# A change to a kernel

A Trainium2 kernel in raw Bass. Each change is traced through the code before it is run; then its result is given, and at the end why.

## The inputs

From the reference program:

~~~python
D_MODEL = 1024
BATCH = 1
SEQ = 256
DEPTH = 2
MEM_LEN = 256
N_EVEN = (DEPTH + 1) // 2
N_ODD = DEPTH // 2
MIX_WIDTH = D_MODEL
A_WIDTH = MIX_WIDTH // 2
A_CONV = 3
B_WIDTH = MIX_WIDTH - A_WIDTH
POOL_WINDOWS = (2, 4, 8, 16)
B_GROUP = B_WIDTH // len(POOL_WINDOWS)
IN_COLS = 3 * A_WIDTH + B_WIDTH
C_CONV = 31
XATTN_HEADS = 4
XATTN_HEAD_DIM = D_MODEL // XATTN_HEADS
D_FF = ((8 * D_MODEL // 3 + 255) // 256) * 256
N_EXPERTS = 8
TOP_K = 2
D_FF_EXPERT = 7 * D_MODEL // 2
EPS = 1e-6
HEAD_DIM = 64
ROPE_DIM = HEAD_DIM // 4
ROPE_THETA = 500000.0
NORM_EPS = 1e-6
NEG_INF = -1e30
FORCE_SCORE = 1e6
MOBA_HEADS = D_MODEL // (2 * HEAD_DIM)
MOBA_BLOCK = 256
MOBA_TOPK = 3
MOBA_QCHUNK = 32
DIFF_HEADS = D_MODEL // (4 * HEAD_DIM)
DIFF_VDIM = 2 * HEAD_DIM
DIFF_QCHUNK = 128
MOBA_W = MOBA_HEADS * HEAD_DIM
DIFF_QK_W = DIFF_HEADS * 2 * HEAD_DIM
DIFF_V_W = DIFF_HEADS * DIFF_VDIM
EVEN_IN = 3 * MOBA_W + 2 * DIFF_QK_W + DIFF_V_W
EVEN_MIX = MOBA_W + DIFF_V_W
def setup_inputs(seed=0):
    out = dict(first_inputs(seed))
    for name, value in second_inputs(seed + 1).items():
        if name != "x":
            out[name + "_2"] = value
    return out
def setup_inputs(seed=0):
    import zlib
    import numpy as np
    out = dict(_drawn_inputs(seed))
    spreads = {}
    factors = {'ev_pool_scale': 3.487,
     'od_ln_g': 2.895,
     'od_ln_b': 3.144,
     'xa_norm': 8.0,
     'xa_norm_mem': 3.671,
     'norm1_g_2': 8.0,
     'norm2_g_2': 4.464,
     'final_g_2': 8.281,
     'ev_lambda_2': 8.0,
     'ev_subln_g_2': 8.0,
     'od_cmp_pos_2': 5.312,
     'od_cmp_b1_2': 52.304,
     'od_cmp_b2_2': 64.0,
     'moe_bg_2': 8.0,
     'moe_be_2': 8.0}
    for name, (base, spread) in spreads.items():
        noise = np.random.default_rng([zlib.crc32(name.encode()), seed]).standard_normal(out[name].shape)
        drawn = base * np.exp(spread * noise) if base else spread * noise
        out[name] = jnp.asarray(drawn.astype(out[name].dtype))
    for name, factor in factors.items():
        out[name] = (out[name] * factor).astype(out[name].dtype)
    return out
~~~

## The kernel

This version passes the check below. Parts that the changes do not touch are left out, as marked.

~~~python
from contextlib import ExitStack
import concourse.bass as bass
import numpy as np
from concourse import mybir
F32 = mybir.dt.float32
I32 = mybir.dt.int32
BF16 = mybir.dt.bfloat16
ALU = mybir.AluOpType
ACT = mybir.ActivationFunctionType
AX = mybir.AxisListType
P = 128
T = 256
TC = T // P
D = 1024
KD = D // P
# ... lines 16 to 23 left out
E2, E2_FF = 16, 256
EG, EPG = 4, 4
HD = 64
MOBA_H, DIFF_H, NSA_H, NSA_KV = 8, 4, 16, 4
# ... lines 28 to 38 left out
def _lay(**parts):
    at = 0
    for name, n in parts.items():
        CONST[name] = (at, n)
        at += n
# ... lines 44 to 50 stand in the diff
HP, QP = P // 2, P // 4
CAPS = [3 * QP if i < PAIRED else HP for i in range(E1)]
# ... lines 53 to 58 left out
GROUP_CAP = 3 * QP
DEAL = 4
GROUP_CAPS = [GROUP_CAP, GROUP_CAP, HP, HP]
GROUP_MOST = [T, T // 2, T // 3, T // 4]
GROUP_MORE = [(g, at, min(P, n - at + 1 & ~1)) for g, (n, cap) in enumerate(zip(GROUP_MOST, GROUP_CAPS)) for at in range(cap, n, P)]
def shape_constants():
    c = np.zeros((P, NCONST), np.float32)
    def put(name, a):
        at, n = CONST[name]
        c[:, at:at + n] = np.asarray(a, np.float32).reshape(P, n)
    p = np.arange(P)
    pos = (np.arange(TC)[None, :] * P + p[:, None])
# ... lines 71 to 76 stand in the diff
    for m in range(P):
        if m % HD < half:
# ... lines 79 to 81 left out
    put("rot", rot)
    for b in range(2):
        put(f"dup{b}", (p[:, None] == p[None, :] % HD + HD * b))
    inv = (np.float32(THETA) ** (-np.arange(0, ROPE, 2, dtype=np.float32) / np.float32(ROPE))).astype(np.float32)
    ang = (np.arange(T, dtype=np.float32)[:, None] * inv[None, :]).astype(np.float32)
# ... lines 87 to 140 left out
        self.b, self.n, self.freed, self.before = b, n, freed, before
# ... lines 142 to 149 left out
def stacked_blocks_kernel(nc, A, consts_dram, counts_dram, slots_dram, out):
    with ExitStack() as ctx:
        def sb(name, shape, dt=F32):
            return ctx.enter_context(nc.sbuf_tensor(name, shape, dt))[:]
# ... lines 154 to 157 left out
        xn = sb("xn", [P, KD, T])
        memT = sb("memT", [P, KD, T])
# ... lines 160 to 167 left out
        ones = sb("ones", [P, P])
        mean_of = sb("mean_of", [P, P])
        roots = sb("roots", [P, 3, 2 * DIFF_H])
# ... lines 171 to 175 left out
        router2 = sb("router2", [P, 2, KD, EG + E2])
        gate_w = sb("gate_w", [P, KD, 3 * NSA_H])
        cmp_w2 = sb("cmp_w2", [P, 2, CMP_F // P, HD])
        rowbias = sb("rowbias", [1, 2, EG + E2])
        b2v = sb("b2v", [1, HD])
        lamrow = sb("lamrow", [1, 4, HD])
        lam = sb("lam", [P, 8])
# ... lines 183 to 188 stand in the diff
        gates = sb("gates", [P, TC, 3 * NSA_H])
        mx = sb("mx", [P, 4, TC])
# ... lines 191 to 219 left out
        PBUF = 4
# ... lines 221 to 240 left out
        slot_no, earlier, token_no = (slot_const[:, 0:T], slot_const[:, T:T + P], slot_const[:, T + P:SLOT_BASE])
# ... lines 242 to 263 left out
        x_group = [xn[:, :, i * GROUP_CAP:(i + 1) * GROUP_CAP] for i in range(2)]
        x_group.append(memT.rearrange("p k t -> p (k t)")[:, D + T:].rearrange("p (k n) -> p k n", k=KD))
        x_group.append(zf[:, at_z + 5 * EG:at_z + 5 * EG + KD * GROUP_CAP].rearrange("p (k n) -> p k n", k=KD))
# ... lines 267 to 272 left out
        g_ith = kT[:, 7, 24:24 + EG * EG].rearrange("p (i g) -> p i g", i=EG)
        g_prod = kT[:, 7, 176:176 + TC * EG * EG].rearrange("p (c i g) -> p c i g", c=TC, i=EG)
# ... lines 275 to 280 stand in the diff
        def ada_acc(a):
            home = sq.rearrange("p k t -> p (k t)") if a.in_sq else att
            return home[:, a.i % 2 * WBLK:(a.i % 2 + 1) * WBLK]
        mixed = xn
        PSB = [ctx.enter_context(nc.psum_tensor(f"bank{b}", [P, 512], F32))[:] for b in range(8)]
        def con(name):
            at, n = CONST[name]
            return const[:, at:at + n]
# ... lines 289 to 297 left out
        bank_full = [sem(f"bank_full{b}") for b in range(8)]
        bank_free = [sem(f"bank_free{b}") for b in range(8)]
# ... lines 300 to 317 left out
        root_ready = sem("root_ready")
# ... lines 319 to 350 left out
        xtok_ready = sem("xtok_ready")
        gather_ready = sem("gather_ready")
        gathered = sem("gathered")
# ... lines 354 to 377 left out
        logits_copied = sem("logits_copied")
# ... lines 379 to 394 left out
        def fill(b, freed=None):
# ... lines 396 to 403 left out
        def fill_turn(freed=None):
            turn_at[0] = (turn_at[0] + 1) % 4
            return fill(turn_at[0], freed)
# ... lines 407 to 435 left out
        def col_load(W, at, n=WBLK, to=0):
            src = W[:, at:at + n].rearrange("(k p) n -> p k n", p=P)
            return lambda b: (kblk(b)[:, :, to:to + n], src)
        def row_load(W, at, n=WBLK, to=0):
# ... lines 440 to 467 left out
        def linear(W, c0, n, done, beside=None, starts=None):
# ... lines 469 to 480 left out
        def token_linear(W, c0, n, done, beside=None):
# ... lines 482 to 493 left out
        def root_of(st, freed, bank=None):
# ... lines 495 to 499 left out
        def norm(h_at, to_xn=True, shifted=False, freed=None, bank=None):
            st = Stage()
            st.h, st.raw = h_at, None
            st.sq = count(sq_ready, 4)
            st.xn = count(xn_ready, KD) if to_xn else None
            st.scaled = count(scaled_ready, KD) if shifted else None
            if freed is None:
                freed = (scaled_ready, st.scaled + KD) if shifted else (xn_ready, st.xn + KD)
            root_of(st, freed, bank)
            sum_of(st)
            return st
# ... lines 511 to 515 left out
        def column_norm(h_at, raw, bank=None):
            st = Stage()
            st.h, st.sq, st.xn, st.scaled = h_at, count(sq_ready, 4), None, None
            root_of(st, (var_ready, counted(var_ready) + 1), bank)
            st.sum, st.added = count(sum_ready, 1), 0
            st.raw, st.raws = raw, count(raw_ready, 4)
            return st
        def raw_units(st, units, banks):
            st.raw_units = [(b, u, [f, fill(bank, f.freed)]) for (b, u, f), bank in zip(units, banks)]
            b, u, fills = st.raw_units[-1]
# ... lines 526 to 693 left out
        def cross(l, h_at, kv, beside, beside_out=None):
# ... lines 695 to 747 left out
        route1.fill = fill_turn()
        route1.n, route1.comb = count(route_ready, 1), counted(comb_ready)
        route1.step, route1.turn = count(route_step, 2), count(logits_copied, 1)
# ... lines 751 to 774 left out
        def four_fills(sem):
            return [fill_turn((sem, count(sem, 1) + 1)) for _ in range(4)]
# ... lines 777 to 809 left out
        twin.sq, twin.xn, twin.scaled = count(sq_ready, 4), count(xn_ready, KD), count(scaled_ready, KD)
        twin.spread = count(spread_ready, 1)
        root_of(twin, (evened, counted(evened) + 2))
        twin.again = fill_turn((h_ready, twin.h + 4))
        count(h_ready, 4)
# ... lines 815 to 821 stand in the diff
            st.xtok = four_fills(xtok_ready)
            r.xtok = counted(xtok_ready)
            r.sort_fill = fill_turn()
            r.slots, r.sort, r.most = count(slots_landed, 16), count(sort_ready, 1), count(most_ready, 1)
            r.take = count(gather_ready, 2)
            st.groups, st.steps, st.blocks_begin = [], [], len(blocks)
            st.sg, st.before, st.paired, st.width = counted(sg_ready), [], False, GROUP_CAP
            st.gather = four_fills(gathered) + four_fills(gathered)
            r.weights_fill, r.weights = fill_turn((weights_ready, count(weights_ready, 1) + 1)), counted(weights_ready)
            r.comb = counted(comb_ready)
            r.pos_fills = [fill_turn((comb_ready, count(comb_ready, 1) + 1)) for _ in range(EG // 2)]
# ... lines 833 to 903 left out
        def rope_linear(W, c0, n, raw=None):
# ... lines 905 to 955 left out
        od2.norm = norm(moe2[0].h, shifted=True, freed=(evened, counted(evened) + 2))
# ... lines 957 to 977 left out
        for st in od2.kv:
# ... lines 979 to 998 left out
        for i, st in enumerate(od2.cmp):
# ... lines 1000 to 1019 left out
        for i, st in enumerate(od2.cmp):
# ... lines 1021 to 1066 left out
        def _(sp):
# ... lines 1068 to 1113 left out
            for st in moe2:
# ... lines 1115 to 1128 left out
                with sp.If(sp.value_load(most2[0:1, st.l:st.l + 1], min_val=0, max_val=T) > GROUP_CAP):
                    for b in blocks[at - SLOTS:at]:
                        released(b)
                    for m, (g, at_slot, w) in enumerate(GROUP_MORE):
                        of = sp.value_load(order2[0:1, st.l * EG + g:st.l * EG + g + 1], min_val=0, max_val=EG - 1)
# ... lines 1134 to 1162 left out
        def _(pe):
            def open_bank(f):
                if f.before is not None:
                    pe.wait_ge(*f.before.freed)
                return PSB[f.b]
# ... lines 1168 to 1181 left out
            def shifted_unit(st, i, ready=None, middle=None):
                b, u, fills = st.raw_units[i]
# ... lines 1184 to 1196 left out
            def raws(st):
                return lambda k: pe.wait_ge(raw_ready, st.raws + k // 2 + 1)
# ... lines 1199 to 1232 left out
            def normed(st):
                return lambda k: pe.wait_ge(xn_ready, st.xn + k + 1)
# ... lines 1235 to 1252 left out
            def pe_mean_squares(st, n=10):
                if n:
                    busy(st.idle, n)
                pe.wait_ge(sum_ready, st.sum + 1)
                ps = open_bank(st.fill)
                for c in range(TC):
                    for j in range(2):
                        mm = nc.tensor.matmul(ps[:, c:c + 1], sq[:, j, c * P:(c + 1) * P], mean_of[:, 0:1],
                                              start=j == 0, stop=j == 1)
                mm.then_inc(bank_full[st.fill.b], 1)
# ... lines 1263 to 1268 left out
            def pe_norm(st, n=10):
                pe_mean_squares(st, n)
                pe_roots(st)
                busy(st.idle, 4 if st.scaled is not None else 2)
# ... lines 1273 to 1390 left out
            def pe_memory_kv(st, of=None):
                def ready(k):
# ... lines 1393 to 1413 left out
            def gate_up(x, of=None):
                landed(x.gate)
                landed(x.up)
                for j, f in enumerate(x.units):
                    ps = open_bank(f)
                    src = xn if of is None or j >= 2 else of.raw
                    ready = None if of is None else {0: raws(of), 2: normed(of)}.get(j)
# ... lines 1421 to 1657 left out
            def scatter_slots(st, ready):
                for f in st.y:
                    pe.wait_ge(*f.freed)
                pe.wait_ge(scatter_ready, ready)
# ... lines 1662 to 1681 left out
            def ada_sums(adas):
                for a in adas:
                    pe.wait_ge(ada_ready, a.n + 1)
                    ps = open_bank(a.fill)
# ... lines 1686 to 1698 stand in the diff
                for c in range(TC):
                    mm = nc.tensor.transpose(PSB[st.fill.b][:, T + c * n:T + (c + 1) * n], logit_rows[0:n, c * P:(c + 1) * P],
                                             ident[0:n, 0:n])
                mm.then_inc(logits_turned, 1)
            def pe_spread(fills, x):
                for u, f in enumerate(fills):
# ... lines 1705 to 1710 left out
            def tokens_by_row(fills, route, n, x=xn):
                for i, f in enumerate(fills):
                    if i == 1:
                        turn_logits(route, n)
                    ps = open_bank(f)
                    for k in range(4):
                        mm = nc.tensor.transpose(ps[:, k * P:(k + 1) * P],
                                                 x[:, i % 2 * 4 + k, i // 2 * P:(i // 2 + 1) * P], ident)
                    mm.then_inc(bank_full[f.b], 1)
            def count_tokens(st, chosen, n):
# ... lines 1721 to 1723 left out
                for i, parts in enumerate(([(earlier, 0)], [(ones[:], 0), (earlier, 1)], [(ones[:], 0), (ones[:], 1)])):
                    for m, (w, c) in enumerate(parts):
                        mm = nc.tensor.matmul(ps[:, i * n:(i + 1) * n], w, chosen[:, c, :],
# ... lines 1727 to 1736 stand in the diff
                pe.wait_ge(gather_ready, r.take + 1)
                for k, f in enumerate(st.gather):
                    ps = open_bank(f)
                    for c in range(TC):
                        mm = nc.tensor.matmul(ps[:, 0:EG * GROUP_CAP].rearrange("p (g n) -> p g n", g=EG),
                                              xn_tok[:, c, k * P:(k + 1) * P], g_take[:, :, c, 0:GROUP_CAP],
# ... lines 1743 to 1783 left out
            def pe_excess(st):
                l = st.l
                done, copied, made = excess_product[l], excess_copied[l], excess_made[l]
                pe.wait_ge(most_ready, st.route.most + 1)
# ... lines 1788 to 1953 left out
            pe.wait_ge(xtok_ready, 4)
# ... lines 1955 to 1998 left out
            def twin_spread():
                pe.wait_ge(root_ready, twin.root + 1)
# ... lines 2001 to 2004 left out
            shifted_unit(twin, 0, raws(twin), twin_means)
            twin_turn()
            shifted_unit(twin, 1, None, twin_spread)
            pe_linear(r[1], xn, normed(twin))
            rotate(r[0], 0)
            pe_linear(r[2], xn, None)
# ... lines 2011 to 2016 stand in the diff
            rotate(r[2], 8)
            scores, rest = pe_maps(ev2.att)
# ... lines 2019 to 2036 left out
            pe.wait_ge(root_ready, ev2.heads.root + 1)
# ... lines 2038 to 2095 left out
                        mm = nc.tensor.matmul(ps[:, at:at + QP], part_hid[:, i, o, fc * P:(fc + 1) * P], con("fold"),
                                              start=True, stop=True)
# ... lines 2098 to 2156 left out
        def _(act):
            def full(f):
                act.wait_ge(bank_full[f.b], f.n)
                return PSB[f.b]
# ... lines 2161 to 2165 left out
            def root(st, n=TC):
                act.wait_ge(var_ready, st.var + 1)
                nc.scalar.activation(roots[:, 1, 0:n], roots[:, 0, 0:n], ACT.Sqrt).then_inc(std_ready, 1)
            def shift_rows(st, shift):
                for k in range(KD):
                    act.wait_ge(scaled_ready, st.scaled + k + 1)
                    nc.scalar.activation(xn[:, k, :], xn[:, k, :], ACT.Identity, bias=shift(k)).then_inc(xn_ready, 1)
            def copy_unit(st, dst, i, scale=None, of=None):
                b, u, f = st.units[i]
                d = dst(i)
                if of is not None and i < 2:
                    act.wait_ge(evened, of.even + i + 1)
# ... lines 2178 to 2180 left out
                if scale is None:
                    nc.scalar.copy(d, ps).then_inc(f.freed[0], 1)
                else:
                    nc.scalar.activation(d, ps, ACT.Copy, scale=scale).then_inc(f.freed[0], 1)
            def copy_shifted(st, to, scale=1.0):
                for i, (b, u, fills) in enumerate(st.raw_units):
                    act.wait_ge(evened, st.even + i + 1)
                    for c, f in enumerate(fills):
                        ins = nc.scalar.activation(to[:, 2 * i + c, :], full(f)[:, 0:T], ACT.Identity, scale=scale,
                                                   bias=shift_out[:, i, c:c + 1])
                    ins.then_inc(fills[0].freed[0], 1)
# ... lines 2192 to 2198 left out
            def act_attention(st, q_unit):
                def exps(j):
                    act.wait_ge(score_ready, st.score + j.i + 1)
                    p = p_att[:, j.i % PBUF]
                    for c in range(TC):
                        ins = nc.scalar.activation(p[:, c, 0:j.W], p[:, c, 0:j.W], ACT.Exp,
                                                   bias=mx[:, j.i % PBUF, c:c + 1], accum_out=den[:, j.i % PBUF, c:c + 1])
# ... lines 2206 to 2213 left out
                def output(j):
                    if j.last:
# ... lines 2216 to 2220 left out
                        nc.scalar.copy(dst, ps).then_inc(mix_ready, 1)
# ... lines 2222 to 2235 left out
            def act_maps(st):
                units = st.units
                def exps(u):
                    for half, f in enumerate(u.late_fill):
                        act.wait_ge(score_ready, st.score + 3 * u.i + half + 1)
                        for s in range(2):
                            at = 4 + 2 * half + s
                            ins = nc.scalar.activation(u.late[half][:, s, :], PSB[f.b][:, s * T:(s + 1) * T], ACT.Exp,
                                                       bias=u.less[:, at:at + 1], accum_out=u.mass[:, at:at + 1])
# ... lines 2245 to 2247 left out
                def turned(u):
                    for r, f in enumerate(u.turn):
                        nc.scalar.copy(u.pT[:, r * 2 * T:(r + 1) * 2 * T], full(f)).then_inc(probT_ready, 1)
                def output(u):
# ... lines 2252 to 2255 left out
                    nc.scalar.copy(dst, ps).then_inc(mix_ready, 1)
# ... lines 2257 to 2278 left out
            def act_gates(units, first=0, last=None, w=T, of=None):
                for i in range(first, len(units) if last is None else last):
                    if of is not None and i < 2:
                        act.wait_ge(evened, of.even + i + 1)
# ... lines 2283 to 2286 left out
            def act_turned(st, x, paired=None):
# ... lines 2288 to 2292 left out
                nc.scalar.copy(hid[:, x.c % 2, :, 0:w], ps[:, 0:HC * at].rearrange("p (j t) -> p j t", j=HC)[:, :, 0:w])\
                    .then_inc(bank_free[x.turn.b], 1)
# ... lines 2295 to 2302 left out
            def copy_places(st, w):
                nc.scalar.copy(scatter[0:w, :], full(st.place)[0:w, 0:T]).then_inc(scatter_ready, 1)
            def act_doubles(st):
                for d, x in enumerate(st.doubles):
# ... lines 2307 to 2314 left out
                    else:
# ... lines 2316 to 2318 left out
                        if x.up_part is not None:
                            act.wait_ge(*x.two.tile[2])
                            act.wait_ge(*x.two.tile[3])
                            nc.scalar.copy(y_upper, PSB[x.two.fill.b][HP:P, :]).then_inc(up_parted, 1)
# ... lines 2323 to 2327 left out
            def copy_triple_y(st):
                y0, y1 = st.y
                full(y0)
                nc.scalar.copy(y_slot[0:3 * QP, 0:512], PSB[y0.b][0:3 * QP, :])
                nc.scalar.copy(y_slot[HP:3 * QP, 512:D], PSB[y0.b][3 * QP:P, :]).then_inc(y_ready, 1)
                nc.scalar.copy(y_upper, full(y1)[HP:P, :]).then_inc(y_halved, 1)
            def act_gathered(st):
                for i, f in enumerate(st.gather):
                    nc.scalar.copy(xn[:, 2 * i:2 * i + 2, 0:st.width],
                                   full(f).rearrange("p (c t) -> p c t", c=2)[:, :, 0:st.width]).then_inc(gathered, 1)
            def act_spread(fills):
# ... lines 2339 to 2354 stand in the diff
            def act_route(st, *parts):
                act.wait_ge(route_step, st.step + 1)
# ... lines 2357 to 2359 left out
            def copy_group_y(x):
                if x.paired:
                    nc.scalar.copy(y_slot[:, 0:512], full(x.y[0])).then_inc(y_ready, 1)
                else:
                    copy_triple_y(x)
# ... lines 2365 to 2380 stand in the diff
                    c0, c1 = x.c
                    if prev is not None:
# ... lines 2383 to 2408 left out
            def act_excess(st):
                l = st.l
                done, copied, made = excess_product[l], excess_copied[l], excess_made[l]
                act.wait_ge(most_ready, st.route.most + 1)
# ... lines 2413 to 2421 stand in the diff
                            nc.scalar.activation(gate_lower[0][0:w, :], PSB[0][0:w, :], ACT.Silu).then_inc(copied, 1)
                            act.wait_ge(done, 9 * m + 4 + 3 * n)
                            nc.scalar.copy(hid[:, 0, :, 0:w], PSB[2].rearrange("p (j t) -> p j t", j=HC)[:, :, 0:w])\
                                .then_inc(copied, 1)
                        act.wait_ge(done, 9 * m + 8)
                        for half in range(2):
                            ins = nc.scalar.copy(y_slot[0:w, half * 512:(half + 1) * 512], PSB[4 + half][0:w, :])
# ... lines 2429 to 2468 left out
            for i in range(4):
# ... lines 2470 to 2475 left out
                for c in range(2):
                    nc.scalar.activation(sg[:, c, :], PSB[f.b][:, c * T:(c + 1) * T], ACT.Sigmoid,
                                         bias=col("od_pw1_b", KD + 2 * i + c)).then_inc(sg_ready, 1)
# ... lines 2479 to 2496 left out
            for st in moe1:
# ... lines 2498 to 2502 left out
                if st.paired:
                    nc.scalar.copy(y_slot[:, 0:512], full(st.y[0])).then_inc(y_ready, 1)
# ... lines 2505 to 2508 left out
            with act.If(act.value_load(order[0:1, E1:E1 + 1], min_val=0, max_val=T) > CAPS[0]):
                for m, (rank, at, w) in enumerate(MORE):
# ... lines 2511 to 2515 left out
                    nc.scalar.copy(scatter[0:w, :], PSB[6][0:w, 0:T]).then_inc(more_placed, 1)
# ... lines 2517 to 2521 left out
                    for half in range(2):
                        act.wait_ge(more_full, m * PER + 4 + HC * N1 + half + 1)
                        nc.scalar.copy(y_slot[0:w, half * 512:(half + 1) * 512], PSB[4 + half][0:w, :]).then_inc(more_y, 1)
# ... lines 2525 to 2527 left out
            nc.scalar.copy(rstd[0:2, :], PSB[twin.fill.b][0:2, T:2 * T]).then_inc(twin_copied, 1)
# ... lines 2529 to 2531 left out
            nc.scalar.activation(lam[0:1, 4:6], lam[0:1, 2:4], ACT.Exp).then_inc(lam_step, 1)
# ... lines 2533 to 2554 left out
            for i, st in enumerate(od2.kv):
# ... lines 2556 to 2558 left out
                for b, c, f in st.vu:
                    nc.scalar.copy(vtok[:, c, i * KW:(i + 1) * KW], full(f)[:, 0:KW]).then_inc(proj_ready, 1)
# ... lines 2561 to 2568 left out
            for i, st in enumerate(od2.cmp):
                for o, f in enumerate(st.pfills):
                    nc.scalar.copy(part_hid[:, i, o, :], full(f)[:, 0:CMP_F]).then_inc(cmp_ready, 1)
            for i, st in enumerate(od2.cmp):
                ps = full(st.hfill)
                for fc in range(CMP_F // P):
                    src, bias = ps[:, 2 * fc * QP:2 * (fc + 1) * QP], col("od_cmp_b1_2", 2 * i + fc)
# ... lines 2576 to 2584 left out
            for i, st in enumerate(od2.cmp):
                ps = full(st.ofill)
                if i == 0:
                    for hb in range(2):
                        half = slice(hb * HD, (hb + 1) * HD)
                        nc.scalar.activation(kcmp[half, :, :, hb, :].rearrange("p c o n -> p o c n"),
                                             ps[half, 0:2 * QP].rearrange("p (o c n) -> p o c n", o=2, c=2),
                                             ACT.Identity, bias=col("cmp_b2k", 0)[half]).then_inc(cmp_ready, 1)
                else:
                    for e in range(2):
                        nc.scalar.activation(vcmp[:, :, e, :], ps[:, 0:2 * HD].rearrange("p (c d) -> p c d", c=2),
                                             ACT.Identity, scale=con("rowhalf")[:, e:e + 1]).then_inc(cmp_ready, 1)
            flat_cmp = p_cmp.rearrange("p c h n -> p (c h n)")
            nc.scalar.copy(flat_cmp, full(od2.by_block)).then_inc(blockwise_ready, 1)
# ... lines 2599 to 2603 left out
            def turned_compressed():
                nc.scalar.copy(pT_cmp.rearrange("p h t -> p (h t)"), full(od2.att.second)).then_inc(csoft_ready, 1)
# ... lines 2606 to 2609 left out
            act.wait_ge(root_ready, final2.root + 1)
            for half in range(2):
                nc.scalar.activation(x_tok[:, 0, half * 512:(half + 1) * 512], full(out_fills[2 * half]), ACT.Copy,
                                     scale=roots[:, 1, 0:1]).then_inc(rows_out[0], 1)
# ... lines 2614 to 2617 left out
        def _(dve):
            steps = [0]
            def step(ins):
                steps[0] += 1
                ins.then_inc(vector_step, 1)
                return steps[0]
            def after(n):
                dve.wait_ge(vector_step, n)
            def chain(ins):
                after(step(ins))
            def full(f):
                dve.wait_ge(bank_full[f.b], f.n)
                return PSB[f.b]
# ... lines 2631 to 2634 left out
            def inv_root(st, n=TC, scale=1.0):
                nc.vector.tensor_scalar(roots[:, 0, 0:n], full(st.fill)[:, 0:n], scale, EPS, ALU.mult, ALU.add)\
                    .then_inc(var_ready, 1)
                mend_root(st, n)
            def mend_root(st, n):
# ... lines 2640 to 2644 left out
                nc.vector.scalar_tensor_tensor(y, a, 1.5, y, ALU.add, ALU.mult).then_inc(root_ready, 1)
# ... lines 2646 to 2689 left out
            def normalise_raw(st, first):
                add_squares(st)
                root = root_rows(st)
                chain(nc.vector.tensor_copy(rstd, root))
                even(first)
                dve.wait_ge(raw_ready, st.raws + 4)
                for u in range(4):
                    at = slice(2 * u, 2 * u + 2)
                    nc.vector.tensor_tensor(xn[:, at, :], st.raw[:, at, :], twice(root), ALU.mult).then_inc(xn_ready, 2)
                dve.wait_ge(xn_ready, st.xn + KD)
            def normalise(st, g, shifted=False, given=None, rooted=False, then=None):
                if rooted:
                    dve.wait_ge(spread_ready, st.spread + 1)
                    root = PSB[st.fill.b][:, T:2 * T]
                else:
                    add_squares(st)
                    root = root_rows(st)
                if given is not None:
                    dve.wait_ge(*given)
                dve.wait_ge(h_ready, st.h)
                for k in range(KD):
                    nc.vector.scalar_tensor_tensor(xn[:, k, :], h[:, k, :], g(k), root, ALU.mult, ALU.mult)\
                        .then_inc(scaled_ready if shifted else xn_ready, 1)
                if then is not None:
                    then(root)
                dve.wait_ge(xn_ready, st.xn + KD)
# ... lines 2716 to 2744 left out
            def dve_attention(st, beside):
                def scores(j):
# ... lines 2747 to 2754 left out
                    ins.then_inc(bank_free[j.s_fill.b], 1)
# ... lines 2756 to 2838 left out
            def gated(st, s):
                x, w = st.steps[s], st.width
                if s >= 2:
                    dve.wait_ge(*st.steps[s - 2].used)
                elif st.before is not None:
                    dve.wait_ge(*st.before)
                for j, f in enumerate(x.units):
# ... lines 2846 to 2848 left out
                    nc.vector.tensor_tensor(hj, sg[:, (x.at + j) % 2, 0:w], ps[:, T:T + w], ALU.mult)\
                        .then_inc(bank_free[f.b], 1)
# ... lines 2851 to 2872 left out
            def triple_first(st, x, weights=None):
# ... lines 2874 to 2876 left out
                tile_product(to[HP:3 * QP, :], c0, x.one, slice(3 * QP, P), 3, weights=weights)\
                    .then_inc(bank_free[x.one.fill.b], 1)
# ... lines 2879 to 2889 left out
            def triple_third(st, x, weights=None):
# ... lines 2891 to 2893 left out
                tile_product(to[HP:3 * QP, :], c1, x.three, slice(QP, HP), 1, weights=weights)\
                    .then_inc(bank_free[x.two.fill.b], 1)
# ... lines 2896 to 2918 left out
            def ada_columns(adas):
                for a in adas:
# ... lines 2921 to 2923 left out
                    nc.vector.tensor_reduce(to, full(a.fill).rearrange("p (j n) -> p j n", n=P), AX.X, ALU.add)\
                        .then_inc(bank_free[a.fill.b], 1)
# ... lines 2926 to 2967 left out
            def dve_route1(st, of):
# ... lines 2969 to 2971 left out
                dve.wait_ge(root_ready, of.root + 1)
                nc.vector.tensor_tensor(v, PSB[f.b][:, T:T + TC * E1].rearrange("p (c n) -> p c n", c=TC),
                                        roots[:, 1, 0:TC].unsqueeze(2).to_broadcast([P, TC, E1]), ALU.mult)\
                    .then_inc(bank_free[f.b], 1)
# ... lines 2976 to 2980 left out
                dve.wait_ge(route_step, st.step + 2)
# ... lines 2982 to 2984 left out
                nc.vector.tensor_copy(kT[:, 7, 0:(TC + 1) * E1], full(f)[:, 0:(TC + 1) * E1]).then_inc(bank_free[f.b], 1)
# ... lines 2986 to 2988 left out
                take_slots(0, CAPS[0], of=first_slot).then_inc(gather_ready, 1)
# ... lines 2990 to 3000 left out
                for src, dst in ((slot_of, slot), (comb[:, :, 0:E1], weight)):
                    for c in range(TC):
                        chain(nc.vector.tensor_tensor(prod, is_ith, src[:, c, :].unsqueeze(1).to_broadcast([P, E1, E1]),
# ... lines 3004 to 3007 left out
                chain(nc.vector.tensor_tensor(prod, is_ith, n_tokens.unsqueeze(1).to_broadcast([P, E1, E1]), ALU.mult))
                chain(nc.vector.tensor_reduce(load_of, prod, AX.X, ALU.add))
# ... lines 3010 to 3022 stand in the diff
                v = flat(5, TC * EG, EPG)
                mg, me = mred[:, 0:TC], mred[:, TC:TC + TC * EG]
                pick(gl, EG, TC, rg, con("before4"))
                nc.vector.tensor_scalar(chosen, rg, 1.0, None, ALU.is_lt).then_inc(route_ready, 1)
                chain(nc.vector.tensor_copy(flat(5, TC, E2), el))
# ... lines 3028 to 3032 left out
                nc.vector.tensor_copy(kT[:, 7, 0:(TC + 1) * EG], full(f)[:, 0:(TC + 1) * EG]).then_inc(bank_free[f.b], 1)
# ... lines 3034 to 3045 left out
                nc.vector.tensor_copy(order2[0:1, layer * EG:(layer + 1) * EG], g_order[0:1]).then_inc(order_ready, 1)
# ... lines 3047 to 3058 left out
                takes(0, GROUP_CAP).then_inc(gather_ready, 1)
# ... lines 3060 to 3062 left out
                dve.wait_ge(route_step, st.step + 2)
                chain(nc.vector.tensor_reduce(mg, eg, AX.X, ALU.add))
                chain(nc.vector.reciprocal(mg, mg))
                chain(nc.vector.tensor_tensor(rg, chosen, mg.unsqueeze(2).to_broadcast([P, TC, EG]), ALU.mult))
                chain(top2(ee, re_, EPG, TC * EG, me, ee))
                gw = flat(2, TC * EG, 1).to_broadcast([P, TC * EG, EPG])
# ... lines 3069 to 3071 left out
                chain(nc.vector.tensor_tensor(ranked, g_ith, g_tokens.unsqueeze(1).to_broadcast(square), ALU.mult))
                chain(nc.vector.tensor_reduce(g_load, ranked, AX.X, ALU.add))
                chain(nc.vector.tensor_scalar(g_load[:, EG - 1:], g_load[:, EG - 1:], float(GROUP_CAP - GROUP_CAPS[-1]), None, ALU.add))
                chain(nc.vector.tensor_reduce(g_most[0:1], g_load[0:1], AX.X, ALU.max))
# ... lines 3076 to 3083 stand in the diff
                dve.wait_ge(weights_ready, r.weights)
                def place_group(x):
# ... lines 3086 to 3088 left out
                def add_group(x):
                    dve.wait_ge(h_ready, x.h)
                    add_chunks(x.out, lambda k: mod[:, l, 5, k:k + 1], ALU.mult)
# ... lines 3092 to 3129 left out
            def dve_excess(st):
                l = st.l
                done, copied, made = excess_product[l], excess_copied[l], excess_made[l]
                dve.wait_ge(most_ready, st.route.most + 1)
# ... lines 3134 to 3161 left out
            def rotary(st, at_chunk, tmp=rot_tmp):
                for i, f in enumerate(st.rots):
                    x = z[:, at_chunk + 2 * i:at_chunk + 2 * i + 2, :]
                    nc.vector.tensor_tensor(tmp, full(f).rearrange("p (c t) -> p c t", c=2), twice(con("sin")),
                                            ALU.mult).then_inc(bank_free[f.b], 1)
# ... lines 3167 to 3220 left out
            root = PSB[norm_mem.fill.b][:, T:2 * T]
            for u in range(4):
                mp = memT[:, 2 * u:2 * u + 2, :]
                nc.vector.tensor_tensor(mp, mp, twice(root), ALU.mult).then_inc(mem_scaled, 1)
# ... lines 3225 to 3297 left out
            root = root_rows(conv)
            for k in range(KD):
                nc.vector.scalar_tensor_tensor(conv_y[:, k, :], conv_y[:, k, :], col("od_ln_g", k), root,
# ... lines 3301 to 3303 left out
            add_squares(norm_moe)
            inv_root(norm_moe)
# ... lines 3306 to 3311 stand in the diff
            chain(nc.vector.scalar_tensor_tensor(twin_mean[:, :, 1], g, 1.0 / D, g, ALU.mult, ALU.mult))
            for st in moe1:
# ... lines 3314 to 3356 left out
            nc.vector.tensor_reduce(lam[0:1, 2:4], prod, AX.X, ALU.add).then_inc(lam_step, 1)
            dve.wait_ge(lam_step, 2)
            for i in range(2):
                last = step(nc.vector.tensor_tensor(lam[0:1, 6 + i:7 + i], lam[0:1, 5:6], lam[0:1, 4:5], ALU.subtract))
            after(last)
            nc.vector.tensor_scalar(lam[0:1, 6:8], lam[0:1, 6:8], -LAMBDA0, None, ALU.add).then_inc(lam_ready, 1)
            ev2_tmp = att[:, 8 * T:10 * T].rearrange("p (c t) -> p c t", c=2)
# ... lines 3364 to 3370 stand in the diff
            scores(ev2.att.units[0])
            probs(ev2.att.units[0])
# ... lines 3373 to 3378 left out
            inv_root(ev2.heads, 2 * DIFF_H, D / P)
# ... lines 3380 to 3407 left out
                last = step(nc.vector.tensor_scalar(g0, g0, con("cmprow")[:, c:c + 1], None, ALU.mult))
# ... lines 3409 to 3440 left out
            dve.wait_ge(root_ready, final2.root + 1)
            for half in range(2):
                nc.vector.tensor_scalar(x_tok[:, 1, half * 512:(half + 1) * 512], full(out_fills[2 * half + 1]),
                                        roots[:, 1, 1:2], None, ALU.mult).then_inc(rows_out[1], 1)
# ... lines 3445 to 3470 left out
~~~

## The check

Each version is built for the chip and then run in the instruction-level simulator with its race detector on. The run must end, and the outputs must be finite and agree with the reference within bounds. A version can fail by a data race, a semaphore race, a deadlock, NaN or inf, wrong values, a read of memory that it has not written, or a refusal by the build. The simulator fills memory that was never written with NaN and refuses most reads of bytes that still belong to an earlier tile. The race detector takes semaphore waits and drains, with what follows from them, as order. Queue order serves between TensorE's matmuls and transposes, except in the row-tile case below; on another engine it does not order a compute instruction's write after an earlier compute instruction's read, whatever the distance. It also counts as data races, when nothing orders them, two engines on one PSUM bank and 32-partition quadrant, reads included; two matmuls from different row tiles of one tiling mode into one bank and quadrant; and two Pool instructions in which different Q7 cores both read or both write the same 16 partitions, the cores being counted from each operand's start partition. A wait on an engine's compute instruction covers its earlier compute instructions. Most reads of SBUF or PSUM bytes last written under another tensor's name are refused, padding included.

## Change 1, to the kernel above

~~~diff
--- before.py
+++ after.py
@@ -44,7 +44,7 @@
     return at
 NCMP_PAD = 16
 NCONST = _lay(ident=P, causal=P, rot=P, dup0=P, dup1=P, cos=T, sin=T, cmpmask=TC * NCMP_PAD,
-              cmprow=TC, before8=64, before4=16, fold=P // 4, rowhalf=2)
+              cmprow=TC, before8=64, before4=16, fold=P // 4, rowhalf=2, quads=P // 4, of_quad=4)
 TOP = 2
 MOST = [T] + [min(T, TOP * T // i) for i in range(1, E1)]
 PAIRED = 5
@@ -71,6 +71,8 @@
     put("ident", np.eye(P))
     put("causal", np.where(p[None, :] <= p[:, None], 0.0, NEG))
     put("fold", p[:, None] % (P // 4) == np.arange(P // 4)[None, :])
+    put("quads", p[:, None] // DEAL == np.arange(P // 4)[None, :])
+    put("of_quad", p[:, None] % DEAL == np.arange(DEAL)[None, :])
     put("rowhalf", p[:, None] // NCMP_PAD % 2 == np.arange(2)[None, :])
     rot = np.zeros((P, P))
     half = ROPE // 2
@@ -183,6 +185,8 @@
         cs = sb("cs", [P, KD])
         mod = sb("mod", [P, 2, 6, KD])
         scol = sb("scol", [P, 2, 2, KD])
+        shift_dealt = sb("shift_dealt", [P, 2, KD])
+        route_shift = sb("route_shift", [P, EG + E2])
         logit = sb("logit", [P, TC, EG + E2])
         rt = sb("rt", [P, 6, TC, 16])
         comb = sb("comb", [P, TC, E2])
@@ -275,6 +279,7 @@
         g_order, g_load = kT[:, 7, 232:232 + EG], kT[:, 7, 236:236 + EG]
         comb_by = kT[:, 7, 224:224 + TC * EPG].rearrange("p (c n) -> p c n", c=TC)
         order_f = kT[:, 7, 128:128 + E1 + 1]
+        shift_parts = rt[:, 4:6].rearrange("p i c n -> p (i c n)").rearrange("p (b l k r) -> p b l k r", b=4, l=2, r=DEAL)
         raw_shifted = att[:, 0:KD * (T + 2)].rearrange("p (k t) -> p k t", k=KD)
         def flat(i, g, n):
             return rt[:, i].rearrange("p c n -> p (c n)")[:, 0:g * n].rearrange("p (g n) -> p g n", g=g)
@@ -815,7 +820,8 @@
         def experts(l, h_at):
             st = Stage()
             st.l = l
-            st.norm = norm(h_at, shifted=True)
+            st.norm = column_norm(h_at, memT)
+            st.norm.g = lambda k: scol[:, l, 1, k:k + 1]
             st.route = r = Stage()
             r.fill = fill_turn()
             r.n, r.step, r.turn = count(route_ready, 1), count(route_step, 2), count(logits_copied, 1)
@@ -1686,13 +1692,11 @@
                     for j in range(WBLK // P):
                         mm = nc.tensor.transpose(ps[:, j * P:(j + 1) * P], ada_acc(a)[:, j * P:(j + 1) * P], ident)
                     mm.then_inc(bank_full[a.fill.b], 1)
-            def pe_route(st, W, n, ready, bias=None, x=xn):
-                ps = open_bank(st.fill)[0:n, 0:T]
+            def pe_route(st, W, n, ready, x, opened=False):
+                ps = (PSB[st.fill.b] if opened else open_bank(st.fill))[0:n, 0:T]
                 for k in range(KD):
                     ready(k)
-                    mm = nc.tensor.matmul(ps, W[:, k, :], x[:, k, :], start=k == 0, stop=bias is None and k == KD - 1)
-                if bias is not None:
-                    mm = nc.tensor.matmul(ps, bias, ones[0:1, :].unsqueeze(1).to_broadcast([1, TC, P]), start=False, stop=True)
+                    mm = nc.tensor.matmul(ps, W[:, k, :], x[:, k, :], start=k == 0, stop=k == KD - 1)
                 mm.then_inc(bank_full[st.fill.b], 1)
             def turn_logits(st, n):
                 pe.wait_ge(logits_copied, st.turn + 1)
@@ -1727,10 +1731,16 @@
                                               start=m == 0, stop=m == len(parts) - 1)
                 mm.then_inc(bank_full[st.sort_fill.b], 1)
             def pe_experts(st):
-                pe_norm(st.norm)
                 r = st.route
-                pe_route(r, router2[:, st.l], EG + E2, normed(st.norm), rowbias[:, st.l, :])
-                tokens_by_row(st.xtok, r, EG + E2)
+                n = EG + E2
+                ps = open_bank(r.fill)[:, T + TC * n:T + (TC + 1) * n]
+                for k in range(KD):
+                    nc.tensor.matmul(ps, mod[:, st.l, 3, k:k + 1].to_broadcast([P, P]), router2[:, st.l, k, :],
+                                     start=k == 0, stop=False)
+                nc.tensor.matmul(ps, ones[0:1, :], rowbias[:, st.l, :], start=False, stop=True)
+                pe_route(r, router2[:, st.l], n, raws(st.norm), x=memT, opened=True)
+                pe_mean_squares(st.norm, 0)
+                tokens_by_row(st.xtok, r, n, memT)
                 count_tokens(r, flat(4, TC, EG), EG)
                 busy(st.norm.idle, 7)
                 pe.wait_ge(xtok_ready, r.xtok)
@@ -2011,6 +2021,9 @@
             rotate(r[1], 4)
             pe.wait_ge(lam_ready, 1)
             ps = open_bank(ev2.lam_fill)
+            for b in range(4):
+                nc.tensor.matmul(ps[b * QP:(b + 1) * QP, 8:8 + 2 * KD], con("quads"),
+                                 shift_parts[:, b].rearrange("p l k r -> p (l k r)"), start=True, stop=True)
             nc.tensor.matmul(ps[:, 0:2], ones[0:1, :], lam[0:1, 6:8], start=True, stop=True)\
                 .then_inc(bank_full[ev2.lam_fill.b], 1)
             pe_linear(r[3], xn, None)
@@ -2339,16 +2352,16 @@
                 for u, f in enumerate(fills):
                     nc.scalar.copy(z[:, 2 * u:2 * u + 2, :], full(f).rearrange("p (c t) -> p c t", c=2))\
                         .then_inc(comb_ready, 1)
-            def act_tokens_by_row(fills, of=None):
+            def act_tokens_by_row(fills, of, deal=False):
                 for i, f in enumerate(fills):
                     to = xn_tok[:, i // 2, i % 2 * 512:(i % 2 + 1) * 512]
-                    if of is None:
+                    act.wait_ge(root_ready, of.root + 1)
+                    if deal:
                         dealt_to = xn_tok[:, i // 2, :].rearrange("q (k r p) -> q k p r", r=DEAL, p=P)
                         features = [slice(0, KD // DEAL // 2), slice(KD // DEAL // 2, KD // DEAL)][i % 2]
-                        nc.scalar.copy(dealt_to[:, features], full(f).rearrange("q (k p r) -> q k p r", r=DEAL, p=P))\
-                            .then_inc(xtok_ready, 1)
+                        nc.scalar.activation(dealt_to[:, features], full(f).rearrange("q (k p r) -> q k p r", r=DEAL, p=P),
+                                             ACT.Copy, scale=roots[:, 1, i // 2:i // 2 + 1]).then_inc(xtok_ready, 1)
                     else:
-                        act.wait_ge(root_ready, of.root + 1)
                         nc.scalar.activation(to, full(f), ACT.Copy, scale=roots[:, 1, i // 2:i // 2 + 1]).then_inc(xtok_ready, 1)
             def copy_logits(st, n):
                 nc.scalar.copy(logit_rows[0:n, :], full(st.fill)[0:n, 0:T]).then_inc(logits_copied, 1)
@@ -2365,16 +2378,17 @@
             def act_experts(st):
                 squares(st.norm, h)
                 act.dma_start(slot_const, slots_dram).then_inc(slots_landed, 16)
+                copy_logits(st.route, EG + E2)
                 root(st.norm)
-                shift_rows(st.norm, lambda k: mod[:, st.l, 3, k:k + 1])
-                copy_logits(st.route, EG + E2)
-                act_tokens_by_row(st.xtok)
+                act_tokens_by_row(st.xtok, st.norm, True)
                 act_route(st.route, flat(0, TC, EG), flat(1, TC * EG, EPG))
                 for k, f in enumerate(st.gather):
                     ps = full(f)
-                    nc.scalar.copy(xn[:, k, 0:2 * GROUP_CAP], ps[:, 0:2 * GROUP_CAP])
-                    nc.scalar.copy(x_group[2][:, k, :], ps[:, 2 * GROUP_CAP:3 * GROUP_CAP])
-                    nc.scalar.copy(x_group[3][:, k, :], ps[:, 3 * GROUP_CAP:4 * GROUP_CAP]).then_inc(gathered, 1)
+                    shift = shift_dealt[:, st.l, k:k + 1]
+                    nc.scalar.activation(xn[:, k, 0:2 * GROUP_CAP], ps[:, 0:2 * GROUP_CAP], ACT.Identity, bias=shift)
+                    nc.scalar.activation(x_group[2][:, k, :], ps[:, 2 * GROUP_CAP:3 * GROUP_CAP], ACT.Identity, bias=shift)
+                    nc.scalar.activation(x_group[3][:, k, :], ps[:, 3 * GROUP_CAP:4 * GROUP_CAP], ACT.Identity, bias=shift)\
+                        .then_inc(gathered, 1)
                 act_spread(st.route.pos_fills)
                 prev = None
                 for x in st.groups:
@@ -2413,9 +2427,9 @@
                 with act.If(act.value_load(most2[0:1, l:l + 1], min_val=0, max_val=T) > GROUP_CAP):
                     for m, (g, at, w) in enumerate(GROUP_MORE):
                         act.wait_ge(done, 9 * m + 1)
-                        for i in range(4):
-                            ins = nc.scalar.copy(xn[:, 2 * i:2 * i + 2, 0:w],
-                                                 PSB[i].rearrange("p (c t) -> p c t", c=2)[:, :, 0:w])
+                        for k in range(KD):
+                            ins = nc.scalar.activation(xn[:, k, 0:w], PSB[k // 2][:, k % 2 * T:k % 2 * T + w], ACT.Identity,
+                                                       bias=shift_dealt[:, l, k:k + 1])
                         ins.then_inc(copied, 1)
                         for n in range(2):
                             act.wait_ge(done, 9 * m + 3 + 3 * n)
@@ -3010,13 +3024,17 @@
                 chain(nc.vector.tensor_scalar(load_of[:, PAIRED:], load_of[:, PAIRED:], float(CAPS[0] - CAPS[-1]), None, ALU.add))
                 chain(nc.vector.tensor_reduce(order_f[:, E1:], load_of, AX.X, ALU.max))
                 nc.vector.tensor_copy(order[0:1, E1:], order_f[0:1, E1:]).then_inc(excess_ready, 1)
-            def dve_route2(st, layer):
+            def dve_route2(st, layer, of):
                 f = st.fill
                 n = EG + E2
                 dve.wait_ge(logits_turned, st.turn + 1)
                 src = PSB[f.b][:, T:T + TC * n].rearrange("p (c n) -> p c n", c=TC)
                 gl, el = logit[:, :, 0:EG], logit[:, :, EG:n]
-                nc.vector.tensor_copy(logit[:], src).then_inc(bank_free[f.b], 1)
+                dve.wait_ge(root_ready, of.root + 1)
+                for c in range(TC):
+                    ins = nc.vector.scalar_tensor_tensor(logit[:, c, :], src[:, c, :], roots[:, 1, c:c + 1], route_shift,
+                                                         ALU.mult, ALU.add)
+                ins.then_inc(bank_free[f.b], 1)
                 freed(f)
                 eg, ee = flat(0, TC, EG), flat(1, TC * EG, EPG)
                 rg, re_, chosen = flat(2, TC, EG), flat(3, TC * EG, EPG), flat(4, TC, EG)
@@ -3076,8 +3094,10 @@
                 nc.vector.tensor_copy(most2[0:1, layer:layer + 1], g_most[0:1]).then_inc(most_ready, 1)
             def dve_experts(st):
                 l, r = st.l, st.route
-                normalise(st.norm, lambda k: scol[:, l, 1, k:k + 1], shifted=True)
-                dve_route2(r, l)
+                n = EG + E2
+                nc.vector.tensor_copy(route_shift, full(r.fill)[:, T + TC * n:T + (TC + 1) * n])
+                inv_root(st.norm)
+                dve_route2(r, l, st.norm)
                 f = r.weights_fill
                 nc.vector.tensor_copy(place_weight, full(f)[:, 0:4 * EG].rearrange("p (g i e) -> p g i e", g=EG, i=2))\
                     .then_inc(weights_ready, 1)
@@ -3306,6 +3326,12 @@
             dve_route1(route1, norm_moe)
             ada_scales(0)
             ada_scales(1)
+            for l in range(2):
+                for k in range(KD // DEAL):
+                    step(nc.vector.tensor_tensor(shift_parts[:, :, l, k, :],
+                                                 mod[:, l, 3, k * DEAL:(k + 1) * DEAL].unsqueeze(2).to_broadcast([P, 4, DEAL]),
+                                                 con("of_quad").unsqueeze(1).to_broadcast([P, 4, DEAL]), ALU.mult))
+            after(steps[0])
             g = col("final_norm", 0, KD)
             chain(nc.vector.tensor_tensor(twin_scale, scol[:, 0, 0, :], g, ALU.mult))
             chain(nc.vector.tensor_scalar(twin_mean[:, :, 0], g, 0.0, 1.0 / D, ALU.mult, ALU.add))
@@ -3364,7 +3390,8 @@
             rotary(ev2.ropes[0], 0, ev2_tmp)
             rotary(ev2.ropes[1], 4, ev2_tmp)
             f = ev2.lam_fill
-            nc.vector.tensor_copy(lam[:, 0:2], full(f)[:, 0:2]).then_inc(bank_free[f.b], 1)
+            nc.vector.tensor_copy(shift_dealt.rearrange("p l k -> p (l k)"), full(f)[:, 8:8 + 2 * KD])
+            nc.vector.tensor_copy(lam[:, 0:2], PSB[f.b][:, 0:2]).then_inc(bank_free[f.b], 1)
             freed(f)
             rotary(ev2.ropes[2], 8, ev2_tmp)
             scores, probs, rest = dve_maps(ev2.att)
~~~

### Trace

1. The hunks, in the diff's order.
- `_lay`: adds `quads` (32 columns) and `of_quad` (4) to the constants.
- `shape_constants`: fills both.
- SBUF: adds `shift_dealt` [P,2,8] and `route_shift` [P,20].
- `shift_parts`: a view of `rt[:, 4:6]`, 64 floats.
- `experts`: `norm(h_at, shifted=True)` becomes `column_norm(h_at, memT)` with a `g` attribute.
- `pe_route`: loses `bias`, gains a required `x` and `opened`.
- `pe_experts`: puts a shift-times-router product in columns 296:316 of `r.fill`'s bank, takes logits from memT, then mean squares, then transposes of memT.
- PE at `lam_fill`: four 32-column matmuls into columns 8:24.
- `act_tokens_by_row`: scales by the root and deals.
- `act_experts`: copies logits before the root, drops `shift_rows`, adds the shift at the gather.
- `act_excess`: eight biased copies per trip.
- `dve_route2`: scales logits by the root and adds `route_shift`.
- `dve_experts`: copies `route_shift` from the bank, then calls `inv_root`.
- DVE after `ada_scales`: fills `shift_parts`; at `lam_fill` it copies `shift_dealt`.

2. Constants and space. `put` reshapes to (P, n): `quads` is [128,32] and `of_quad` is [128,4], matching 32 and 4. Growth per partition is 144 + 64 + 80 = 288 bytes. The total cannot be formed, and the growth is small. How `const` is loaded is left out.

3. Is the dealt shift the right feature? `dealt_to` puts feature 512k + 4p + r at block 4k+r, partition p. That feature sits in `mod` chunk 4k + p//32, partition 4(p%32)+r. The matmul for b gives row 32b+m, column (l,k,r): the sum over q of [q//4==m] * mod[q,l,3,4k+b] * [q%4==r] = mod[4m+r,l,3,4k+b]. With p=32b+m they agree. Trial: p=0,k=0,r=0 reads mod[0,...,0]; p=127,k=1,r=3 reads mod[127,...,7], feature 1023 = 512+508+3. The view has 4\*2\*2\*4 = 64 elements, equal to 2\*2\*16 in `rt[:, 4:6]`. It closes.

4. Ordering of `shift_parts`. Eight-wide trips are not needed: l in 0..1 and k in 0..1 give four `step` writes, and `after(steps[0])` waits for all. The later `lam_ready` increment is on DVE and PE waits `lam_ready` before reading. Other users of `rt` between the two points, if any, are in omitted lines; none is printed there. Nothing further can be drawn from this.

5. The four matmuls at `lam_fill`. Output partitions 0, 32, 64, 96 with 32 rows each are legal column tiles, with all 128 contraction rows. Each `start=True` clears bits only in its own quadrant. The following `ps[:, 0:2]` matmul clears bits of the bank but not data, as the Trainium skill's PSUM page states, so columns 8:24 survive. Its `bank_full` increment covers the earlier four. DVE copies `shift_dealt`, and the increment on the later `lam` copy comes before `bank_free`, followed by `freed(f)`. Only DVE is shown reading this bank. It closes.

6. The route product in `pe_experts`. n = 20, T + TC\*n = 296, so the columns are 296:316 on 128 rows. Eight matmuls with `mod[...].to_broadcast([P, P])` as stationary and `router2` as moving give the shift's logits in every row, plus `rowbias` by a ones row. The group finishes before `pe_route` starts its own at k == 0, so the cleared bits do no harm. Then `pe_route` writes [0:20, 0:256] and increments `bank_full[r.fill.b]` once. That single increment announces both regions.

7. Who reads that bank on this increment? ACT, in `act_experts`: `squares`, a DMA start, then `copy_logits`, which is `nc.scalar.copy(logit_rows[0:n, :], full(st.fill)[0:n, 0:T])`. Its `full` waits `bank_full[f.b] >= f.n`. It reads partitions 0:20, quadrant 0. DVE, in `dve_experts`: `nc.vector.tensor_copy(route_shift, full(r.fill)[:, T + TC * n:T + (TC + 1) * n])`. Its `full` waits the same semaphore for the same value and reads partitions 0:128, quadrant 0 included. Columns 0:256 and 296:316 are disjoint, but they are in one 2 KiB bank.

8. Does anything order the two reads? Before the DVE copy nothing waits on `logits_copied` or on any ACT signal that follows the ACT copy. The DVE copy has no `then_inc`, and ACT waits on nothing from DVE between `bank_full` and its copy: `root`, with its `var_ready` wait, comes after `copy_logits`. DVE's `inv_root` and the `logits_turned` wait also come after its copy. Both reads therefore hang from one PE increment and are concurrent. The Trainium skill's PSUM page says that a ScalarE read against a VectorE read on one bank and quadrant raises the collision, whether or not the bytes are disjoint. The check counts reads too.

9. Second pairing in that bank. After `pe_mean_squares` and the first `tokens_by_row` fill, `turn_logits` waits `logits_copied` (ACT) and transposes into columns 256:296 of all 128 rows of that bank. The DVE copy of 296:316 has signalled nothing by then. Could `sum_ready` order it? No increment of it is printed between the copy and `inv_root`. Could the mean-squares bank do so? DVE reads that bank only after its route copy, which puts no order on PE. The later `bank_free` increment comes after the logits have been read. So this PE write against the DVE read is a possible conflict too, though the one in step 8 does not depend on it.

10. Does the stage get that far? `normalise` called `add_squares`, and the new `dve_experts` calls only `inv_root`, whose printed body waits `full(st.fill)`. PE waits `raw_ready` through `raws(st.norm)` and then `sum_ready`. Who writes memT, who reads `st.norm.g` and who adds the squares is left out; the diff adds no reader of `g`, so a hidden user must take it if raw is produced. A missing sum alone would stop PE after `bank_full`, when both reads of step 7 are already free to run. A missing raw would stop it before. The printed lines do not settle that.

11. Root algebra. Logits are root * (W·raw) + W·shift + bias, by `scalar_tensor_tensor(src, roots[:, 1, c], route_shift, mult, add)`; `xn_tok` is root * raw and the shift is added after the one-hot gather. Empty slots become the shift alone instead of 0, which stays finite; how their weights act lies in omitted lines. DVE waits `root_ready` before reading the roots, and the logit copies' last increment covers c = 0. `route_shift` is read by DVE after waits on later DVE work, so it is complete.

12. The excess path reads `PSB[k // 2][:, k % 2 * T : ... + w]`, k=0 to bank 0 column 0 and k=7 to bank 3 column 256, as before the change. `shift_dealt` was written and freed long earlier. No new fault.

13. Ranking. The unordered ACT and DVE reads of `r.fill`'s bank in quadrant 0 follow from printed waits and hold on every schedule in which the stage runs. The PE transpose against the DVE read is the same kind. A hang from hidden norm hookups is possible but unsupported. Forecast: the race detector reports a PSUM bank conflict in the first `experts` stage.

Verdict before the run: it fails with a data race (chance of passing: 7 in 100).

### Result

The version failed with a data race.

~~~text
PsumBankConflict: PSUM bank conflict (core 0): Activation READ(bank1) and the earlier DVE READ(bank1) both use PSUM bank 1, partitions 0-31, and nothing orders them: the earlier instruction is DVE instruction #1169 and engine Activation is only synchronized with DVE instructions through #1166.
Prior Instruction I-19779 : DVE TensorCopy wait:S[bank_full1]>=83 out=[dt.float32@route_shift_set:[[20, 128], [1, 20]]] in=[dt.float32@bank1_set+296:[[512, 128], [1, 20]]] 
Current Instruction I-16149 : ACT TensorCopy wait:S[bank_full1]>=83 out=[dt.float32@sq_set+768:[[2048, 20], [1, 256]]] in=[dt.float32@bank1_set:[[512, 20], [1, 256]]]  update:S[logits_copied]++1
~~~

## Trying a fix

Steps 7 and 8 found this fault: DVE #1169, the `route_shift` copy, and ACT's `copy_logits` both wait only for `bank_full1` >= 83, on bank 1, partitions 0-31. Taking the copy after `logits_turned` also orders it after the PE transpose of step 9.

~~~diff
--- before.py
+++ after.py
@@ -3031,4 +3031,5 @@
                 src = PSB[f.b][:, T:T + TC * n].rearrange("p (c n) -> p c n", c=TC)
                 gl, el = logit[:, :, 0:EG], logit[:, :, EG:n]
+                chain(nc.vector.tensor_copy(route_shift, PSB[f.b][:, T + TC * n:T + (TC + 1) * n]))
                 dve.wait_ge(root_ready, of.root + 1)
                 for c in range(TC):
@@ -3095,6 +3096,4 @@
             def dve_experts(st):
                 l, r = st.l, st.route
-                n = EG + E2
-                nc.vector.tensor_copy(route_shift, full(r.fill)[:, T + TC * n:T + (TC + 1) * n])
                 inv_root(st.norm)
                 dve_route2(r, l, st.norm)
~~~

PE signals `logits_turned` after its transposes, which waited for `logits_copied`, so the moved copy follows both other users of the bank. The transposes write columns 256:296 and leave the data of 296:316. `bank_free` still comes after the copy, and `chain` orders `route_shift` before its readers. The main risk is hidden: `dve_experts` no longer calls `add_squares`, so `sum_ready` may be missing and PE may hang. Wrong values from later lines are a smaller risk. Chance of passing: 74 in 100.

The patched version passed the check.

The pass confirms that the reads are now ordered; the `sum_ready` risk did not occur (the patched version was not run on a chip). The patch cures the fault and keeps the change. It gives up the overlap of the `route_shift` copy with the work before `logits_turned`. The `chain` has a use: the copy now comes after `inv_root`, so the wait for `root_ready` would not cover it. No run tested it alone.

## Why change 1 failed

The rule comes from the check: two engines on one PSUM bank and quadrant must be ordered, reads included. The Trainium skill's PSUM page says the same of the chip: a ScalarE read beside a VectorE read collides even on disjoint columns, so a chip would be exposed whenever the two overlap (not run). Before the change DVE first read this bank after `logits_turned`, which follows `logits_copied`.

The trace in hindsight. The forecast named the right fault; the message does not name the stage. Step 8 decided it, on the waits that step 7 set out. A clause of step 5 is false, without effect on the forecast: it says that the increment on the later `lam` copy comes before `bank_free`, but that increment is the one on `bank_free`. Recounted: 144 + 64 + 80 = 288 bytes, columns 296:316, four `step` writes, feature 1023. Step 9's second pairing, the PE transpose into 256:296 against the DVE copy, follows from the printed waits, but no run names it; in the patched version the copy comes after `logits_turned`, which orders that pair as well. The pass also settles step 10's doubt about the norm hookups and the doubts of steps 4 and 11 about `rt` and empty slots, as far as the simulator's check goes. Steps 4, 10 and 11 rested partly on left-out lines.

To carry over. When a new product is parked in spare columns of a PSUM bank that another engine already reads, list every read and write of that bank, not only the reads released by its full signal. Then find what orders each pair on two different engines that share a 32-partition quadrant, since disjoint columns do not separate them.
